# A change to a kernel

A Trainium2 kernel in raw Bass. Each change is traced through the code before it is run; then its result is given, and at the end why.

## The inputs

From the reference program:

~~~python
D_MODEL = 2048
BATCH = 1
SEQ = 256
DEPTH = 2
DEC_BATCH = 8
DEC_SEQ = 1
PAST_LEN = 2048
PAGE_SIZE = 128
N_EVEN = (DEPTH + 1) // 2
N_ODD = DEPTH // 2
EPS = 1e-6
NEG_INF = -1e30
A_HEADS = 16
A_KV_HEADS = 4
A_GROUP = A_HEADS // A_KV_HEADS
HEAD_DIM = 64
A_WIDTH = A_HEADS * HEAD_DIM
A_KV_WIDTH = A_KV_HEADS * HEAD_DIM
WINDOW = 128
SWA_BLOCK = 128
ROPE_THETA = 10000.0
CONV_DIM = D_MODEL // 2
CONV_W = 3
GLA_HEADS = 4
GLA_WIDTH = D_MODEL // 2
GLA_DV = GLA_WIDTH // GLA_HEADS
GLA_DK = GLA_DV // 2
GLA_K_WIDTH = GLA_HEADS * GLA_DK
GLA_RANK = 16
GLA_TAU = 16.0
GLA_CHUNK = 64
POOL_DIM = D_MODEL // 2
POOL_WINDOWS = (2, 4, 8, 16)
POOL_GROUPS = 4
POOL_GDIM = POOL_DIM // POOL_GROUPS
POOL_BUF = 15
D_FF = -(-8 * D_MODEL // (3 * 256)) * 256
EVEN_IN = A_WIDTH + 2 * A_KV_WIDTH + 3 * CONV_DIM
EVEN_OUT = A_WIDTH + CONV_DIM
ODD_IN = 2 * GLA_K_WIDTH + 2 * GLA_WIDTH + GLA_RANK + POOL_DIM
ODD_OUT = GLA_WIDTH + POOL_DIM
~~~

The reference program's inputs, by name, type and shape:

~~~text
x_prompt: float32 [1, 256, 2048]
x_sample: float32 [8, 1, 2048]
cache_swa_k: float32 [1, 8, 128, 4, 64]
cache_swa_v: float32 [1, 8, 128, 4, 64]
state_conv: float32 [1, 8, 2, 1024]
state_gla: float32 [1, 8, 4, 128, 256]
state_pool: float32 [1, 8, 15, 1024]
norm_mix: float32 [2, 2048]
norm_ffn: float32 [2, 2048]
w_in_even: float32 [1, 2048, 4608]
w_out_even: float32 [1, 2048, 2048]
q_norm: float32 [1, 64]
k_norm: float32 [1, 64]
attn_sinks: float32 [1, 16]
conv_w: float32 [1, 3, 1024]
w_in_odd: float32 [1, 2048, 4112]
w_out_odd: float32 [1, 2048, 2048]
w_alpha_up: float32 [1, 16, 512]
b_alpha: float32 [1, 512]
gla_out_norm: float32 [1, 256]
w_pool: float32 [1, 4, 256, 256]
pool_scale: float32 [1, 1024]
w_gate: float32 [2, 2048, 5632]
w_up: float32 [2, 2048, 5632]
w_down: float32 [2, 5632, 2048]
~~~

## The kernel

This version passes the check below. Parts that the changes do not touch are left out, as marked.

~~~python
from contextlib import ExitStack
import numpy as np
import concourse.bass as bass
from concourse import mybir
F32 = mybir.dt.float32
F32R = mybir.dt.float32r
BF16 = mybir.dt.bfloat16
I32 = mybir.dt.int32
ALU = mybir.AluOpType
ACT = mybir.ActivationFunctionType
AX = mybir.AxisListType.X
P = 128
D = 2048
TP, NB = 256, 8
T = TP + NB
KC = D // P
FF = 5632
FC = FF // P
HD, NH, NKV, GRP = 64, 16, 4, 4
PAST = 2048
EPS = 1e-6
GH, GDK, GDV = 4, 128, 256
# ... lines 23 to 28 left out
AHEAD = 3
IN_UNITS = KC // 2
EVEN_GROUPS = 9
ATT = 31
U_EVEN = 0
U_OUT_E = U_EVEN + EVEN_GROUPS * IN_UNITS
U_FFN0 = U_OUT_E + 4 * IN_UNITS
GU_ITERS = FF // COLS
DN_UNITS = FC // 2
U_DN0 = U_FFN0 + GU_ITERS * 2 * IN_UNITS
U_ODD = U_DN0 + 4 * DN_UNITS
U_OUT_O = U_ODD + 8 * IN_UNITS + 2
# ... lines 41 to 43 left out
G_EVEN = 4
G_OUT_E = G_EVEN + EVEN_GROUPS
G_FFN0 = G_OUT_E + 4
G_DN0 = G_FFN0 + 2 * GU_ITERS
G_ODD = G_DN0 + 4
G_OUT_O = G_ODD + 9
G_FFN1 = G_OUT_O + 4
G_DN1 = G_FFN1 + 2 * GU_ITERS
V_MIX, V_FFN, V_CONV, V_PSC, V_BAL, V_GLA, V_Q, V_K = 0, 32, 64, 88, 96, 100, 102, 103
# ... lines 53 to 91 left out
    return np.ascontiguousarray(np.concatenate(rows, axis=0).T)
def decoder_step(nc, a, o):
# ... lines 94 to 97 left out
    with ctx:
# ... lines 99 to 101 left out
        def put(name, shape, at, dt=F32):
# ... lines 103 to 119 left out
        acc4, sq4 = sqs[:, 0, :, :], sqs[:, 1, :, :]
# ... lines 121 to 196 left out
        ps = ctx.enter_context(nc.psum_tensor("ps", [P, 8, 512], F32))
# ... lines 198 to 202 left out
        units_done = sem("units_done")
        tile_done = sem("tile_done")
        evac_t = sem("evac_t")
        evac_g = sem("evac_g")
# ... lines 207 to 209 left out
        sq_done = sem("sq_done")
        acc_sum = sem("acc_sum")
        acc_done = sem("acc_done")
# ... lines 213 to 230 left out
        dv = sem("dv")
# ... lines 232 to 243 left out
        sc_done = sem("sc_done")
# ... lines 245 to 324 left out
        y_ok = sem("y_ok")
        d_y = sem("d_y")
        def at_turn(eng, i, step, first):
            if i is None:
                return first
            return i * step + first if isinstance(i, int) else eng.snap(i * step + first)
# ... lines 331 to 338 left out
        def split_hi(act, n, i=None, step=0, up=None):
            if beyond(n, i, step):
                return
            landed = at_turn(act, i, 16 * step // RING, 16 * (n // RING + 1))
            if up is not None:
                up = at_turn(act, i, up[1], up[0])
            free = at_turn(act, i, step, n - RING + 1)
# ... lines 346 to 348 left out
            if n >= RING:
                act.wait_ge(units_done, free)
# ... lines 351 to 353 left out
        def split_lo(dve, n, i=None, step=0):
            if beyond(n, i, step):
                return
            dve.wait_ge(hi_done, at_turn(dve, i, step, n + 1))
            for dst, src, hi in zip(pieces(wlo, n, True), pieces(raw, n), pieces(whi, n, True)):
                ins = dve.tensor_tensor(dst, src, hi.bitcast(F32), ALU.subtract)
            ins.then_inc(lo_done, 1)
        block = ctx.enter_context(nc.Block())
        @block.sync
        def _(sp):
            def load(n, w, row, col, i=None, step=0, up=None):
                p = P if up is None else HD
                src = [w[r:r + 2 * p, :].rearrange("(k p) n -> p k n", p=p)[:, :, bass.ds(col, COLS)] for r in (row, up or row)]
                if n >= RING:
                    sp.wait_ge(lo_done, at_turn(sp, i, step, n - RING + 1))
# ... lines 369 to 380 left out
            with sp.Fori(0, 2, 1) as i:
                for g, base in enumerate((2560, 3584, 1536)):
                    col = sp.snap(i * COLS + base)
                    for j in range(IN_UNITS):
                        load(n0 + IN_UNITS * g + j, w_even, 2 * P * j, col, i=i, step=3 * IN_UNITS)
            with sp.Fori(0, 2, 1) as i:
                for h in range(2):
                    col = i * (2 * COLS) + COLS * h
                    for j in range(IN_UNITS):
                        n = U_OUT_E + IN_UNITS * h + j
                        if j not in ATTN_UNITS:
                            load(n, w_out_e, 2 * P * OUT_E_ORDER[j], col, i=i, step=2 * IN_UNITS)
# ... lines 393 to 395 left out
                        load(n, w_out_e, lower, col if lower else (i * 2 + h) * COLS, i=i, step=2 * IN_UNITS, up=lower + 4 * HD)
            def ffn(layer, n_gu, n_dn):
                with sp.Fori(0, GU_ITERS, 1) as i:
                    col = sp.snap(i * COLS)
                    for h, w in enumerate((a["w_gate"][layer], a["w_up"][layer])):
                        for j in range(IN_UNITS):
                            load(n_gu + IN_UNITS * h + j, w, 2 * P * j, col, i=i, step=2 * IN_UNITS)
                with sp.Fori(0, 2, 1) as i:
                    for h in range(2):
                        col = i * (2 * COLS) + COLS * h
                        for j in range(DN_UNITS):
                            load(n_dn + DN_UNITS * h + j, a["w_down"][layer], 2 * P * j, col, i=i, step=2 * DN_UNITS)
            ffn(0, U_FFN0, U_DN0)
            n = U_ODD
            for base in ODD_COLS:
                if base is None:
# ... lines 412 to 417 left out
                else:
                    for j in range(IN_UNITS):
                        load(n, w_odd, 2 * P * j, base)
                        n += 1
            assert n == U_OUT_O
            with sp.Fori(0, 2, 1) as i:
                for h in range(2):
                    col = i * (2 * COLS) + COLS * h
                    for j in range(IN_UNITS):
                        row = 2 * P * OUT_O_ORDER[j]
                        load(U_OUT_O + IN_UNITS * h + j, w_out_o, row, col if row else (i * 2 + h) * COLS, i=i, step=2 * IN_UNITS)
            ffn(1, U_FFN1, U_DN1)
        @block.tensor
        def _(pe):
            def unit(n, yhi, ylo, k0, bank, first, last, i=None, step=0, taken=None, single=False):
                pe.wait_ge(lo_done, at_turn(pe, i, step, n + 1))
                s = n % RING
                for t in range(4):
                    if taken is not None and t < 3:
                        pe.wait_ge(evac_t, taken[0] + t)
                    if taken is not None and t == 3:
                        pe.wait_ge(evac_g, taken[1])
# ... lines 440 to 446 left out
                mm.then_inc(units_done, 1)
            def norm_sum(m):
                if m == 0:
                    pe.wait_ge(acc_done, 3)
                    chunks = 4
                else:
                    pe.wait_ge(acc_sum, m)
                    chunks = 1
                for t in range(chunks):
                    mm = pe.matmul(ps[:, 4, 0:T], ones[:, :], acc4[:, t, :], start=t == 0, stop=t == chunks - 1)
                mm.then_inc(ss_done, 1)
            def input_T(g):
                pe.wait_ge(d_x[g], 16)
                if g:
                    pe.wait_ge(evac_g, g)
# ... lines 462 to 486 left out
            def qk_sum(q, n):
# ... lines 488 to 494 left out
                for t in range(n):
                    mm = pe.matmul(ps[:, 4 + t, 0:T], blk, sq4[:, t, :], start=True, stop=True)
                mm.then_inc(qss, 1)
            def qk_rot(q, c0, n):
                pe.wait_ge(qnorm, q + 1)
                for t in range(n):
                    mm = pe.matmul(ps[:, 4 + t, 0:T], rot, qk[:, c0 + t, :], start=True, stop=True)
# ... lines 502 to 585 left out
            for u in range(EVEN_GROUPS * IN_UNITS):
# ... lines 587 to 595 left out
                if u == 5:
                    pe.wait_ge(evac_g, 4)
# ... lines 598 to 602 left out
                for q, (c0, n) in enumerate(((0, 4), (4, 4), (8, 2))):
                    if u == IN_UNITS * q + 8:
                        qk_sum(q, n)
                    if u == IN_UNITS * q + 13:
                        qk_rot(q, c0, n)
                if u == 30:
                    kv_T()
                i, at = divmod(u - ATT, 4)
                if at == 0 and 1 <= i <= 8:
                    attend(i - 1)
                if at == 0 and 0 <= i < 8:
                    scores(i)
                if at == 3 and 0 <= i < 8:
# ... lines 616 to 629 left out
            def out_proj(U, G, order, tiles, even):
                with pe.Fori(0, 2, 1) as i:
                    for h in range(2):
                        for j in range(IN_UNITS):
                            if j == 0:
                                pe.wait_ge(evac_g, at_turn(pe, i, 2, G - 1) if h == 0 else at_turn(pe, i, 2, G))
                            if h == 1 and j == 0:
                                if even:
                                    pe.wait_ge(ct_ok, 2)
                                else:
                                    pe.wait_ge(ostd, 1)
                            if even and h == 0 and j in (0, 2):
                                pe.wait_ge(conv_l, 1 + j // 2)
                            if even and h == 0 and j == 3:
                                pe.wait_ge(o_done, 9)
                            if not even and h == 0 and j in (0, 2):
                                pe.wait_ge(pml, 4 + 2 * j)
                            if not even and h == 0 and j in (4, 6):
                                pe.wait_ge(ocl, j // 2 - 1)
                            taken = None
                            if h == 0 and j == 0:
                                taken = (tiles - 2, at_turn(pe, i, 1, G))
                            unit(U + IN_UNITS * h + j, yh, yl, 2 * order[j], 4 * h, j == 0, j == IN_UNITS - 1,
                                 i=i, step=2 * IN_UNITS, taken=taken)
            def ffn(layer, U, G, m):
                def gate_up(i, peeled):
                    for h in range(2):
                        for j in range(IN_UNITS):
                            if j == 0:
                                pe.wait_ge(evac_g, at_turn(pe, i, 2, G - 1 + h))
                            if peeled and h == 0:
                                pe.wait_ge(xl_done, 4 * m + j // 2 + 1)
                            if peeled and h == 1 and j == 0:
                                pe.wait_ge(rstd_done, m + 1)
                            unit(U + IN_UNITS * h + j, xh, xl, 2 * j, 4 * h, j == 0, j == IN_UNITS - 1,
                                 i=i, step=2 * IN_UNITS)
                            if peeled and h == 0 and j == 5:
                                pe.wait_ge(evac_g, G)
                                norm_sum(m)
                gate_up(None, True)
                with pe.Fori(1, GU_ITERS, 1) as i:
                    gate_up(i, False)
                U2, G2 = U + 2 * IN_UNITS * GU_ITERS, G + 2 * GU_ITERS
                hid = GU_ITERS * (layer + 1)
                with pe.Fori(0, 2, 1) as i:
                    for h in range(2):
                        for j in range(DN_UNITS):
                            if j == 0:
                                pe.wait_ge(evac_g, at_turn(pe, i, 2, G2 - 1 + h))
# ... lines 679 to 682 left out
                            if layer == 1 and j == 0:
                                pe.wait_ge(y_ok, at_turn(pe, i, 2, 2))
                            unit(U2 + DN_UNITS * h + j, hh, hl, 2 * j, 4 * h, j == 0, j == DN_UNITS - 1,
                                 i=i, step=2 * DN_UNITS)
                            if layer == 1 and (h, j) in ((1, 2), (1, DN_UNITS - 1)):
                                k = 0 if j == 2 else 1
                                stage = (gbuf, ubuf)[k]
                                pe.wait_ge(evac_g, at_turn(pe, i, 2, G2 + k + 1))
# ... lines 691 to 696 left out
            out_proj(U_OUT_E, G_OUT_E, OUT_E_ORDER, 3 * EVEN_GROUPS, True)
            ffn(0, U_FFN0, G_FFN0, 1)
            def gate_rank():
                pe.wait_ge(evac_g, G_ODD + 2)
# ... lines 701 to 704 left out
            def att():
                pe.wait_ge(kd_ok, 1)
                pe.wait_ge(zb_ok, 1)
                for h in range(GH):
                    for n in range(NCH):
                        r = CH * (n % 2)
                        q = 2 * h + n // 2
                        mm = pe.matmul(ps[r:r + CH, 4, q * CH:(q + 1) * CH], sq4[:, h, n * CH:(n + 1) * CH],
# ... lines 713 to 722 left out
            def v_T(half):
                pe.wait_ge(evac_g, G_ODD + 4 + half)
# ... lines 725 to 744 left out
            def gla_out(h):
# ... lines 746 to 751 left out
                for e in range(2):
                    for n in range(NCH):
                        r, q = CH * (n % 2), n // 2
                        out = ps[:, 4 if n % 2 == 0 else 7, e * P + q * CH:e * P + (q + 1) * CH]
                        c0 = h * GDV + e * P
                        mm = pe.matmul(out, vtok[r:r + CH, q, c0:c0 + P], attS[r:r + CH, 2 * h + q, :],
# ... lines 758 to 797 left out
            def pool_T(half, part):
                pe.wait_ge(evac_g, G_ODD + 6 + half)
# ... lines 800 to 820 left out
            def out_sum():
# ... lines 822 to 824 left out
                for h in range(GH):
                    for e in range(2):
                        q = 2 * (h % 2) + e
                        mm = pe.matmul(ps[:, 4 + h, 0:T], ones[:, :], (sq4 if h < 2 else acc4)[:, q, :], start=e == 0, stop=e == 1)
                mm.then_inc(oss, 1)
            tiles_before = 3 * EVEN_GROUPS
            for q, (col, s0) in enumerate(zip(ODD_COLS, ODD_FIRST)):
                G = G_ODD + q
                units = IN_UNITS if col is not None else 2
                for j in range(units):
                    s = s0 + j
                    n = U_ODD + s
                    if col is None:
# ... lines 838 to 844 left out
                        mm.then_inc(units_done, 1)
                    else:
                        if q == 0:
                            pe.wait_ge(xl_done, 8 + j // 2 + 1)
                        if q == 0 and j == 0:
                            pe.wait_ge(evac_g, G - 1)
                        if q == 2 and j == 0:
                            pe.wait_ge(evac_g, G)
                        unit(n, xh, xl, 2 * j, 0, j == 0, j == IN_UNITS - 1, single=True,
                             taken=(tiles_before - 2, G) if q > 2 and j == 0 else None)
                    if s == 5:
                        pe.wait_ge(evac_g, G_ODD)
# ... lines 857 to 890 left out
            out_proj(U_OUT_O, G_OUT_O, OUT_O_ORDER, tiles_before, False)
            ffn(1, U_FFN1, G_FFN1, 3)
        @block.scalar
        def _(act):
            steps = [0]
            def own(ins):
                steps[0] += 1
                ins.then_inc(ac, 1)
                act.wait_ge(ac, steps[0])
# ... lines 900 to 903 left out
            def norm_prep(m, g, G, base, i=None):
                taken = at_turn(act, i, 2, G + 1)
                added = 3 * m + max(g - 1, 0) if i is None else at_turn(act, i, 1 + g, 3 * m)
                c0 = 4 * g
                act.wait_ge(evac_g, taken)
                if i is not None or g > 1:
                    act.wait_ge(acc_done, added)
                c = c0 if i is None else act.snap(i * 8 + c0)
                for t in range(4):
                    ins = act.activation(xh[:, c0 + t, :] if i is None else xh[:, bass.ds(c + t, 1), :],
                                         x[:, c0 + t, :] if i is None else x[:, bass.ds(c + t, 1), :], ACT.Copy,
                                         scale=vec[:, base + c0 + t:base + c0 + t + 1] if i is None
                                         else vec[:, bass.ds(c + base + t, 1)])
                ins.then_inc(xh_done, 1)
                slot = slice(min(g, 1), min(g, 1) + 1) if i is None or g else bass.ds(i, 1)
                act.activation(sqs[:, slot, :, :].rearrange("p o c t -> p (o c t)"),
                               (x[:, c0:c0 + 4, :] if i is None else x[:, bass.ds(c, 4), :]).rearrange("p c t -> p (c t)"),
                               ACT.Square).then_inc(sq_done, 1)
            def inverse_root(r, v, sums, count):
                own(act.activation(r, sums, ACT.Ln, scale=1.0 / count, bias=eps[:, :]))
                act.activation(r, r, ACT.Exp, scale=-0.5)
                return act.activation(v, sums, ACT.Identity, scale=1.0 / count, bias=eps[:, :])
            def root(m):
                act.wait_ge(ss_done, m + 1)
                inverse_root(seed[:, :], acc4[:, 0, :], ps[:, 4, 0:T], D).then_inc(std_done, 1)
            split_hi(act, 0)
            act.wait_ge(d_vec, 16)
            norm_prep(0, 0, 0, V_MIX)
            split_hi(act, 1)
            norm_prep(0, 1, 1, V_MIX)
# ... lines 934 to 974 left out
            for u in range(EVEN_GROUPS * IN_UNITS):
                n = U_EVEN + u + AHEAD
                split_hi(act, n)
                if u == 0:
                    norm_prep(0, 2, 2, V_MIX)
# ... lines 980 to 983 left out
                if u == 2:
                    norm_prep(0, 3, 3, V_MIX)
# ... lines 986 to 995 left out
                if u in (10, 11, 12, 13):
                    r, p = divmod(u - 10, 2)
                    src = a["attn_sinks"][0, 8 * p + 4 * r:8 * p + 4 * r + 4].unsqueeze(1).unsqueeze(2)
                    at = HD * r + 32 * p
                    act.dma_start(sink_col[at:at + 32, :], src.broadcast_to([4, NB, 1])).then_inc(d_sink, 16)
# ... lines 1001 to 1008 left out
                for q, (c0, nq) in enumerate(((0, 4), (4, 4), (8, 2))):
                    if u == IN_UNITS * q + 7:
                        act.wait_ge(evac_g, G_EVEN + q + 1)
                        if q:
                            act.wait_ge(qnorm, q)
                        act.activation(sq4[:, 0:nq, :], qk[:, c0:c0 + nq, :], ACT.Square).then_inc(qsq, 1)
                    if u == IN_UNITS * q + 9:
                        act.wait_ge(qss, q + 1)
                        inverse_root(ubuf[:, 0:nq, :], sq4[:, 0:nq, :], ps[:, 4:4 + nq, 0:T], HD).then_inc(qstd, 1)
# ... lines 1018 to 1033 left out
                i, at = divmod(u - ATT, 4)
                if at == 0 and 1 <= i <= 8:
                    out_hi(i - 1)
                if at == 0 and 0 <= i < 8:
                    exps(i)
                if at == 3 and 0 <= i < 8:
# ... lines 1040 to 1058 left out
            def out_proj(U, G, m, base, split_rows):
                with act.Fori(0, 2, 1) as i:
                    for h in range(2):
                        for j in range(IN_UNITS):
                            n = U + IN_UNITS * h + j + AHEAD
                            up = (16 * (h + 1), 32) if split_rows and (j + AHEAD) in ATTN_UNITS else None
                            split_hi(act, n, i=i, step=2 * IN_UNITS, up=up)
                        norm_prep(m, h, G + h, base, i=i)
            def ffn(layer, U, G, m):
                def gate_up(i, peeled):
                    for k in range(2 * IN_UNITS):
                        split_hi(act, U + k + AHEAD, i=i, step=2 * IN_UNITS)
                        if peeled and k == 5:
                            root(m)
                        if k == IN_UNITS - 1:
                            act.wait_ge(evac_g, at_turn(act, i, 2, G + 1))
                            act.activation(gbuf[:, :, :], gbuf[:, :, :], ACT.Silu).then_inc(silu_done, 1)
                    act.wait_ge(h_ready, at_turn(act, i, 1, 11 * layer + 1))
                    dst = hh[:, 0:4, :] if i is None else hh[:, bass.ds(act.snap(i * 4), 4), :]
                    act.activation(dst, ubuf[:, :, :], ACT.Copy).then_inc(hh_done, 1)
                gate_up(None, True)
                with act.Fori(1, GU_ITERS, 1) as i:
                    gate_up(i, False)
                U2, G2 = U + 2 * IN_UNITS * GU_ITERS, G + 2 * GU_ITERS
                if layer == 0:
                    with act.Fori(0, 2, 1) as i:
                        for h in range(2):
                            for j in range(DN_UNITS):
                                split_hi(act, U2 + DN_UNITS * h + j + AHEAD, i=i, step=2 * DN_UNITS)
                            norm_prep(2, h, G2 + h, V_MIX + KC, i=i)
                    return
                def rows_out(i, k):
                    col = at_turn(act, i, 2 * COLS, COLS * k)
# ... lines 1092 to 1094 left out
                    act.activation(sq4[:, :, :].rearrange("p a t -> p (a t)")[:, 0:2 * COLS], psf[:, 2048 * k:2048 * k + 2 * COLS], ACT.Copy)
                    act.activation(acc4[0:NB, :, :].rearrange("p a t -> p (a t)")[:, 0:COLS], ps[0:NB, 4 * k + 2, :], ACT.Copy).then_inc(y_ok, 1)
                    act.wait_ge(y_ok, 2 * i + k + 3)
                    act.dma_start(y_prompt[0].rearrange("(q p) d -> p q d", q=2)[:, :, bass.ds(col, COLS)],
                                  sq4[:, :, :].rearrange("p a t -> p (a t)")[:, 0:2 * COLS].rearrange("p (q d) -> p q d", q=2)
                                  ).then_inc(d_y, 16)
                    act.dma_start(y_sample.rearrange("b s d -> (b s) d")[:, bass.ds(col, COLS)],
                                  acc4[0:NB, :, :].rearrange("p a t -> p (a t)")[:, 0:COLS]).then_inc(d_y, 16)
                for i in range(2):
                    for k in range(2 * DN_UNITS):
                        split_hi(act, U2 + k + AHEAD, i=i, step=2 * DN_UNITS)
                        if k == DN_UNITS + 2:
                            rows_out(i, 0)
                    rows_out(i, 1)
            out_proj(U_OUT_E, G_OUT_E, 1, V_FFN, True)
# ... lines 1110 to 1112 left out
            act.wait_ge(evac_g, G_ODD)
            act.wait_ge(units_done, U_ODD)
# ... lines 1115 to 1144 left out
            for s in range(U_OUT_O - U_ODD):
                split_hi(act, U_ODD + s + AHEAD)
                if s == 5:
                    root(2)
                if s == 11:
                    act.wait_ge(zb_ok, 1)
                    own(act.activation(sq4[:, :, :], acc4[:, :, :], ACT.Abs))
                if s == 12:
                    own(act.activation(sq4[:, :, :], sq4[:, :, :], ACT.Exp, scale=-1.0))
                    act.activation(sq4[:, :, :], sq4[:, :, :], ACT.Ln, bias=ones[:, 0:1]).then_inc(ln_ok, 1)
                if s == 15:
                    act.wait_ge(b_ok, 1)
                    act.activation(acc4[:, :, :], gbuf[:, :, :], ACT.Exp, scale=1.0 / 16)
                    act.activation(sq4[:, :, :], gbuf[:, :, :], ACT.Exp, scale=-1.0 / 16).then_inc(eb_ok, 1)
# ... lines 1159 to 1198 left out
                for half in range(2):
# ... lines 1200 to 1216 left out
                    if s == 57 + 8 * half:
                        act.wait_ge(evac_g, G_ODD + 8 + half)
# ... lines 1219 to 1222 left out
                if s == 56:
                    act.wait_ge(so_ps, 16)
                    own(act.activation(oF[:, :, TP:T], ps[:, 7, 0:64].rearrange("p (c b) -> p c b", c=8), ACT.Copy))
                if s == 57:
                    act.wait_ge(kd_ok, 1)
                    act.activation(sq4, oF[:, 0:4, :], ACT.Square)
                    act.activation(acc4, oF[:, 4:8, :], ACT.Square).then_inc(osq, 1)
# ... lines 1230 to 1232 left out
            out_proj(U_OUT_O, G_OUT_O, 3, V_FFN + KC, False)
# ... lines 1234 to 1252 left out
        def _(dve):
            steps = [0]
            def own(ins):
                steps[0] += 1
                ins.then_inc(dv, 1)
                dve.wait_ge(dv, steps[0])
            def norm_rest(r, c0, base, i=None):
                dve.wait_ge(xh_done, at_turn(dve, i, 2, r + 1))
                c = c0 if i is None else dve.snap(i * 8 + c0)
                for t in range(4):
                    at = slice(c0 + t, c0 + t + 1) if i is None else bass.ds(c + t, 1)
# ... lines 1264 to 1269 stand in the diff
                return dve.scalar_tensor_tensor(out, scratch, 1.5, r, ALU.add, ALU.mult)
            def norm_factor(m):
                dve.wait_ge(std_done, m + 1)
                refine(seed[:, :], acc4[:, 0, :], acc4[:, 1, :], rstd[:, :]).then_inc(rstd_done, 1)
                dve.wait_ge(rstd_done, m + 1)
            def take(G, dst, scale, tiles=4, done=None):
                for t in range(tiles):
                    if t == 3:
                        dve.wait_ge(units_done, done)
                    else:
                        dve.wait_ge(tile_done, take.tiles + t + 1)
                    ins = dve.tensor_tensor(dst(t), ps[:, t, 0:T], scale, ALU.mult)
                    ins.then_inc(evac_g if t == tiles - 1 else evac_t, 1)
# ... lines 1283 to 1285 left out
            def take_input(g):
                dve.wait_ge(head_done, g + 1)
                dve.tensor_copy(x[:, 4 * g:4 * g + 4, :], ps[:, 4:8, 0:T]).then_inc(evac_g, 1)
            take_input(0)
            split_lo(dve, 0)
            norm_rest(0, 0, V_MIX)
            take_input(1)
            split_lo(dve, 1)
            norm_rest(1, 4, V_MIX)
            split_lo(dve, 2)
# ... lines 1296 to 1298 left out
            def row_max(i):
# ... lines 1300 to 1302 left out
                own(dve.reduce_max(small[:, b:b + 4], psf[:, 4 * 512:4 * 512 + 4 * nk].rearrange("p (g k) -> p g k", g=4), AX))
                own(dve.scalar_tensor_tensor(small[:, b + 4:b + 8], small[:, b:b + 4], -HD ** -0.5,
                                             nsink_row[:, 4 * kv:4 * kv + 4], ALU.mult, ALU.min))
                dve.tensor_tensor(small[:, b + 8:b + 12], small[:, b + 4:b + 8], sink_row[:, 4 * kv:4 * kv + 4],
                                  ALU.add).then_inc(negm_done, 1)
            def normalise(i):
# ... lines 1309 to 1311 left out
                own(dve.tensor_tensor(small[:, b + 12:b + 16], small[:, b + 12:b + 16], small[:, b + 16:b + 20], ALU.add))
                own(dve.reciprocal(small[:, b + 20:b + 24], small[:, b + 12:b + 16]))
                dve.tensor_tensor(prob[:, i % 2, :, 0:nk], prob[:, i % 2, :, 0:nk],
                                  small[:, b + 20:b + 24].unsqueeze(2).broadcast_to([P, GRP, nk]), ALU.mult).then_inc(pn_done, 1)
            def out_lo(i):
                q, kv, p, r, nk = item(i)
                dve.wait_ge(oh_done, i + 1)
                at = (slice(r, r + HD), slice(4 * p, 4 * p + 4), slice(q * P, (q + 1) * P))
                dve.tensor_tensor(yl[at], ps[r:r + HD, 6, :].rearrange("p (g t) -> p g t", g=4), yh[at].bitcast(F32),
                                  ALU.subtract).then_inc(o_done, 1)
            def conv(h, j):
                for t in range(4):
                    w = vec[:, V_CONV + 8 * j + 4 * h + t:V_CONV + 8 * j + 4 * h + t + 1]
                    for dst, src in ((gbuf[:, t, 0:TP], conv_in[:, t, j:j + TP]),
                                     (gbuf[:, t, TP:T], conv_in[:, t, 258 + NB * j:266 + NB * j])):
                        if j == 0:
                            ins = dve.tensor_scalar(dst, src, w, None, ALU.mult)
                        else:
                            ins = dve.scalar_tensor_tensor(dst, src, w, dst, ALU.mult, ALU.add)
                own(ins)
            for u in range(EVEN_GROUPS * IN_UNITS):
                done = U_EVEN + u + 1
# ... lines 1334 to 1339 stand in the diff
                    take_input(2)
                    norm_rest(2, 8, V_MIX)
                if u == 2:
                    take_input(3)
                    norm_rest(3, 12, V_MIX)
                if u == 16:
                    dve.wait_ge(d_sink, 16 * 5)
                    dve.wait_ge(d_vec, 16)
                    dve.wait_ge(evac_g, 4)
# ... lines 1349 to 1351 left out
                    dve.tensor_tensor(dg[:, :], ident[:, 0:HD], ident[:, HD:P], ALU.add)
                    own(dve.memset(conv_in[:, :, 0:2], 0.0))
                    own(dve.memset(qd[:, :, :, :, :], 0.0))
                if j == IN_UNITS - 1:
                    if g < 3:
                        take(G_EVEN + g, lambda t: qk[:, 4 * g + t, :] if 4 * g + t < 10 else vF[:, t - 2, :], rstd[:, :], done=done)
                    else:
                        h, part = divmod(g - 3, 3)
                        if part == 0:
                            take(G_EVEN + g, lambda t: gbuf[:, t, :], rstd[:, :], done=done)
                        elif part == 1:
                            take(G_EVEN + g, lambda t: ubuf[:, t, :], rstd[:, :], done=done)
                            dve.wait_ge(evac_g, G_EVEN + g + 1)
# ... lines 1365 to 1371 left out
                        else:
                            take(G_EVEN + g, lambda t: ubuf[:, t, :], rstd[:, :], done=done)
                if j == IN_UNITS - 1:
                    split_lo(dve, U_EVEN + u + AHEAD)
                for h in range(2):
                    if u == (48, 71)[h]:
                        dve.wait_ge(evac_g, G_EVEN + 6 + 3 * h)
# ... lines 1379 to 1386 left out
                for q, (c0, n) in enumerate(((0, 4), (4, 4), (8, 2))):
                    cs = slice(c0, c0 + n)
                    gain = vec[:, V_Q:V_Q + 1] if q < 2 else vec[:, V_K:V_K + 1]
                    if u == IN_UNITS * q + 10:
                        dve.wait_ge(qstd, q + 1)
                        own(refine(ubuf[:, 0:n, :], sq4[:, 0:n, :], gbuf[:, 0:n, :], ubuf[:, 0:n, :]))
                        dve.scalar_tensor_tensor(qk[:, cs, :], qk[:, cs, :], gain, ubuf[:, 0:n, :], ALU.mult, ALU.mult).then_inc(qnorm, 1)
                    if u == IN_UNITS * q + 13:
# ... lines 1395 to 1398 left out
                        own(dve.tensor_tensor(qk[:, cs, :], qk[:, cs, :], cos, ALU.mult))
                        dve.tensor_tensor(qk[:, cs, :], qk[:, cs, :], gbuf[:, 0:n, :], ALU.add).then_inc(qk_ready, 1)
                        dve.wait_ge(qk_ready, q + 1)
                i, at = divmod(u - ATT, 4)
                if at == 0 and 1 <= i <= 8:
                    out_lo(i - 1)
                if at == 0 and 0 <= i < 8:
                    row_max(i)
                if at == 1 and 0 <= i < 8:
# ... lines 1408 to 1414 left out
                if u == 63:
                    for p in range(2):
                        k = qk[:, 8 + p, TP:T].unsqueeze(1).broadcast_to([P, 4, NB])
                        ins = dve.tensor_tensor(prod[:, 32 * p:32 * p + 32].rearrange("p (c b) -> p c b", c=4),
                                                qk[:, 4 * p:4 * p + 4, TP:T], k, ALU.mult)
                    ins.then_inc(prod_ok, 1)
                if u == 65:
                    dve.wait_ge(sR_done, 1)
                    own(dve.reduce_max(small[:, 48:49], ps[:, 5, 0:P + 1], AX))
                    own(dve.scalar_tensor_tensor(small[:, 49:50], small[:, 48:49], -HD ** -0.5, nsink_col[:, :], ALU.mult, ALU.min))
                    dve.tensor_tensor(small[:, 50:51], small[:, 49:50], sink_col[:, :], ALU.add).then_inc(nS_done, 1)
                if u == 66:
                    dve.wait_ge(eS_done, 1)
                    own(dve.tensor_tensor(small[:, 51:52], small[:, 51:52], small[:, 52:53], ALU.add))
                    own(dve.reciprocal(small[:, 53:54], small[:, 51:52]))
                    own(dve.tensor_scalar(pS[:, 0:P + 1], pS[:, 0:P + 1], small[:, 53:54], None, ALU.mult))
                    dve.tensor_scalar(dg[:, :], dg[:, :], pS[:, P:P + 1], None, ALU.mult).then_inc(pS_ok, 1)
                if u == 68:
                    dve.wait_ge(pvS, 1)
                    dve.wait_ge(pTS_ok, 1)
                    for p in range(2):
                        v = vF[:, p, TP:T].unsqueeze(1).broadcast_to([P, 4, NB])
                        ins = dve.tensor_tensor(prod[:, 32 * p:32 * p + 32].rearrange("p (c b) -> p c b", c=4),
                                                pTS[:, P + 32 * p:P + 32 * p + 32].rearrange("p (c b) -> p c b", c=4), v, ALU.mult)
                    own(ins)
                    for r in range(2):
                        rows = slice(HD * r, HD * (r + 1))
                        mine = ps[rows, 7, 0:P].rearrange("p (q b r c) -> p q r c b", q=2, b=NB, r=2)[:, :, r, :, :]
                        sums = prod[rows, :].rearrange("p (q c b) -> p q c b", q=2, c=4)
                        ins = dve.tensor_tensor(sums, mine, sums, ALU.add)
                    ins.then_inc(oS_ok, 1)
                if u == 69:
                    dve.wait_ge(oh_done, 9)
# ... lines 1448 to 1473 stand in the diff
                            dve.wait_ge(units_done, at_turn(dve, i, 2 * IN_UNITS, U + IN_UNITS))
                            dve.tensor_tensor(gbuf[:, :, :], ps[:, 0:4, 0:T], scale, ALU.mult).then_inc(evac_g, 1)
                    dve.wait_ge(units_done, at_turn(dve, i, 2 * IN_UNITS, U + 2 * IN_UNITS))
                    dve.tensor_tensor(ubuf[:, :, :], ps[:, 4:8, 0:T], scale, ALU.mult).then_inc(evac_g, 1)
                    evac_g_then = at_turn(dve, i, 2, G + 2)
                    silu_done_then = at_turn(dve, i, 1, it + 1)
                    dve.wait_ge(evac_g, evac_g_then)
                    dve.wait_ge(silu_done, silu_done_then)
                    dve.tensor_tensor(ubuf[:, :, :], ubuf[:, :, :], gbuf[:, :, :], ALU.mult).then_inc(h_ready, 1)
                    at = slice(0, 4) if i is None else bass.ds(dve.snap(i * 4), 4)
                    dve.wait_ge(hh_done, at_turn(dve, i, 1, it + 1))
                    dve.tensor_tensor(hl[:, at, :], ubuf[:, :, :], hh[:, at, :].bitcast(F32), ALU.subtract).then_inc(hid_done, 1)
                gate_up(None, True)
# ... lines 1487 to 1500 stand in the diff
                        for j in range(DN_UNITS):
                            split_lo(dve, U2 + DN_UNITS * h + j + AHEAD, i=i, step=2 * DN_UNITS)
                        c = 8 * i + 4 * h
                        stage = (gbuf, ubuf)[h]
                        dve.wait_ge(units_done, U2 + DN_UNITS * (2 * i + h + 1))
                        if i:
# ... lines 1507 to 1513 stand in the diff
            def gla_states(h):
                dve.wait_ge(dl_ps, h + 1)
                if h >= 2:
                    dve.wait_ge(go_ps, h - 1)
                    dve.wait_ge(d_go[h % 2], 16)
                own(dve.tensor_copy(st[:, h % 2, 0, :], ps[:, 5, 0:GDV]))
                for n in range(1, NCH):
                    ins = dve.scalar_tensor_tensor(st[:, h % 2, n, :], st[:, h % 2, n - 1, :],
                                                   acc4[:, h, CH * n + CH - 1:CH * n + CH],
                                                   ps[:, 5 + n % 2, (n // 2) * GDV:(n // 2 + 1) * GDV], ALU.mult, ALU.add)
                    if n < NCH - 1:
                        own(ins)
                ins.then_inc(st_ok, 1)
            def dec_state(q):
# ... lines 1528 to 1530 left out
                for k in range(2):
                    h = 2 * hp + k
                    ins = dve.scalar_tensor_tensor(sgl[:, q % 4, k, :], sgl[:, q % 4, k, :], acc4[:, h, TP + b:TP + b + 1],
                                                   ps[:, 5 + q % 2, k * GDV:(k + 1) * GDV], ALU.mult, ALU.add)
                ins.then_inc(sg_ok, 1)
            def window_means(g):
# ... lines 1537 to 1546 left out
                dve.scalar_tensor_tensor(dmix[:, :, 16:TP], sm[:, :, 16:TP], 1.0 / w, u[:, :, 16:TP], ALU.mult, ALU.subtract)
                dve.tensor_tensor(dmix[:, :, 0:16], sm[:, :, 0:16], cnt, ALU.mult)
                own(dve.reduce_sum(small[:, 0:16].rearrange("p (c b) -> p c b", c=2),
                                   ext[:, cp:cp + 2, 271:399].rearrange("p c (b j) -> p c b j", b=NB)[:, :, :, 16 - w:16], AX))
                dve.tensor_tensor(dmix[:, :, 0:16], dmix[:, :, 0:16], u[:, :, 0:16], ALU.subtract)
                dve.scalar_tensor_tensor(dmix[:, :, TP:T], small[:, 0:16].rearrange("p (c b) -> p c b", c=2), 1.0 / w, new,
                                         ALU.mult, ALU.subtract).then_inc(dmix_ok, 1)
            for s in range(U_OUT_O - U_ODD):
                done = U_ODD + s + 1
# ... lines 1556 to 1561 stand in the diff
                    take(G_ODD, lambda t: qg[:, t, :], rstd[:, :], done=done)
                if q == 1:
                    dve.wait_ge(units_done, done)
                    dve.tensor_tensor(zr[:, :], ps[0:16, 0, 0:T], rstd[0:16, :], ALU.mult).then_inc(evac_g, 1)
                if q == 2:
                    take(G_ODD + 2, lambda t: kg[:, t, :], rstd[:, :], done=done)
                if q in (3, 4):
                    if q == 4:
                        dve.wait_ge(vt_ps, 1)
                    take(G_ODD + q, lambda t: vf[:, t, :], rstd[:, :], done=done)
                if q in (5, 6):
# ... lines 1573 to 1575 left out
                    for t in range(4):
                        if t == 3:
                            dve.wait_ge(units_done, done)
# ... lines 1579 to 1581 left out
                        dve.tensor_tensor(ext[:, t, 286:399:16], ps[:, t, TP:T], rstd[:, TP:T], ALU.mult
                                          ).then_inc(evac_g if t == 3 else evac_t, 1)
                    take.tiles += 3
                if q in (7, 8):
                    take(G_ODD + q, lambda t: gbuf[:, t, :], rstd[:, :], done=done)
                if q is not None:
                    split_lo(dve, U_ODD + s + AHEAD)
                if s == 10:
                    dve.wait_ge(gk_ps, 1)
                    for h in range(GH):
                        ins = dve.tensor_scalar(acc4[:, h, :], ps[:, 4 + h, 0:T], vec[:, V_BAL + h:V_BAL + h + 1], None, ALU.add)
# ... lines 1593 to 1596 left out
                if s == 13:
                    dve.wait_ge(ln_ok, 1)
                    dve.wait_ge(zb_ok, 1)
                    own(dve.scalar_tensor_tensor(acc4[:, :, :], acc4[:, :, :], 0.0, sq4[:, :, :], ALU.min, ALU.subtract))
                if s == 14:
                    dve.wait_ge(d0_ok, 3)
                    flat = [z[:, :, :].rearrange("p h t -> p (h t)") for z in (gbuf, d0, acc4)]
                    dve.tensor_tensor_scan(flat[0], flat[1], flat[2], 0.0, ALU.mult, ALU.add).then_inc(b_ok, 1)
                if s == 17:
                    scale = GDK ** -0.5
                    dve.wait_ge(eb_ok, 1)
                    dve.wait_ge(evac_g, G_ODD + 3)
                    dve.wait_ge(b_ok, 1)
                    own(dve.tensor_scalar(qsamp[:, :, :], qg[:, :, TP:T], scale, None, ALU.mult))
                    dve.scalar_tensor_tensor(qg[:, :, :], qg[:, :, :], scale, acc4[:, :, :], ALU.mult, ALU.mult)
                    dve.tensor_tensor(sq4[:, :, :], kg[:, :, :], sq4[:, :, :], ALU.mult).then_inc(kd_ok, 1)
# ... lines 1613 to 1640 left out
                if s == 59:
                    dve.wait_ge(ostd, 1)
                    dve.wait_ge(go_ok, 4)
                    own(refine(vf[:, :, :], ubuf[:, :, :], sq4, vf[:, :, :]))
                if 0 <= s - 40 < 16:
                    dec_state(s - 40)
                for half in range(2):
# ... lines 1648 to 1656 left out
                    if s == 60 + 2 * half:
                        for t in range(4):
                            c = 4 * half + t
                            ins = dve.scalar_tensor_tensor(oF[:, c, :], oF[:, c, :], vec[:, V_GLA + c % 2:V_GLA + c % 2 + 1],
                                                           vf[:, c // 2, :], ALU.mult, ALU.mult)
                        own(ins)
                    hs = slice(4 * half, 4 * half + 4)
                    if s == (61, 65)[half]:
                        dve.wait_ge(sg_silu, half + 1)
                        dve.tensor_tensor(oF[:, hs, :], oF[:, hs, :], gbuf[:, :, :], ALU.mult).then_inc(oc_ok, 1)
                    if s == (63, 65)[half]:
# ... lines 1668 to 1674 stand in the diff
            steps = [0]
            def own(ins):
# ... lines 1677 to 1700 stand in the diff
            pool.wait_ge(ms_done, 2)
            pool.memset(d0[:, :, 0:TP:CH], 0.0).then_inc(d0_ok, 2)
            pool.memset(d0[:, :, TP:T], 0.0).then_inc(d0_ok, 1)
            def window_sums(g):
                w, cp = WIN[g], 2 * (g % 2)
                pool.wait_ge(evac_g, G_ODD + 6 + g // 2)
                pool.wait_ge(pad_ok, 1)
                pool.wait_ge(b_ok, 1)
                if g:
                    pool.wait_ge(dmix_ok, g)
                src = ext[:, cp:cp + 2, 0:PB + TP]
                k, n, lvl = 1, PB + TP, 0
                while k < w:
                    n -= k
                    dst = tree[:, lvl, :, 0:n]
                    ins = pool.tensor_tensor(dst, src[:, :, 0:n], src[:, :, k:k + n], ALU.add)
                    k *= 2
                    if k < w:
                        own(ins)
                    src, lvl = dst, 1 - lvl
# ... lines 1721 to 1727 stand in the diff
        "w_gate", "w_up", "w_down"]
_OUTS = [(1, TP, D), (NB, 1, D), (1, 1, P, NKV, HD), (1, 1, P, NKV, HD), (1, 1, 2, 1024), (1, 1, GH, GDK, GDV),
         (1, 1, PB, 1024), (1, NB, P, NKV, HD), (1, NB, P, NKV, HD), (1, NB, 2, 1024), (1, NB, GH, GDK, GDV),
         (1, NB, PB, 1024)]
def kernel(**inputs):
    import concourse.bacc as bacc
    from concourse.bass_utils import run_bass_kernel_spmd
    arrays = {n: np.ascontiguousarray(inputs[n]) for n in _INS}
    arrays["consts"] = constants()
# ... lines 1737 to 1743 left out
~~~

## The check

Each version is built for the chip and then run in the instruction-level simulator with its race detector on. The run must end, and the outputs must be finite and agree with the reference within bounds. A version can fail by a data race, a semaphore race, a deadlock, NaN or inf, wrong values, a read of memory that it has not written, or a refusal by the build. The simulator fills memory that was never written with NaN and refuses most reads of bytes that still belong to an earlier tile.

## Change 1, to the kernel above

~~~diff
--- before.py
+++ after.py
@@ -1264,6 +1264,15 @@
                     g = vec[:, base + c0 + t:base + c0 + t + 1] if i is None else vec[:, bass.ds(c + base + t, 1)]
                     ins = dve.scalar_tensor_tensor(xl[:, at, :], x[:, at, :], g, xh[:, at, :].bitcast(F32), ALU.mult, ALU.subtract)
                 ins.then_inc(xl_done, 1)
+            def add_squares(m, g):
+                dve.wait_ge(sq_done, 4 * m + g + 1)
+                if g > 1:
+                    dve.wait_ge(acc_done, 3 * m + g - 1)
+                dve.tensor_tensor(acc4, acc4, sq4, ALU.add).then_inc(acc_done, 1)
+                if g == 3 and m:
+                    dve.wait_ge(acc_done, 3 * m + 3)
+                    own(dve.tensor_tensor(acc4[:, 0:2, :], acc4[:, 0:2, :], acc4[:, 2:4, :], ALU.add))
+                    dve.tensor_tensor(acc4[:, 0, :], acc4[:, 0, :], acc4[:, 1, :], ALU.add).then_inc(acc_sum, 1)
             def refine(r, v, scratch, out):
                 own(dve.tensor_tensor(scratch, r, r, ALU.mult))
                 own(dve.scalar_tensor_tensor(scratch, scratch, -0.5, v, ALU.mult, ALU.mult))
@@ -1334,6 +1343,10 @@
                 g, j = divmod(u, IN_UNITS)
                 if j < IN_UNITS - 1:
                     split_lo(dve, U_EVEN + u + AHEAD)
+                if u == 0:
+                    dve.wait_ge(y_ok, 2)
+                if u in (0, 2, 4):
+                    add_squares(0, u // 2 + 1)
                 if u == 5:
                     norm_factor(0)
                 if u == 0:
@@ -1448,26 +1461,29 @@
                     dve.wait_ge(oS_ok, 1)
                     dve.tensor_tensor(yl[:, 0:8, TP:T], prod[:, :].rearrange("p (c b) -> p c b", c=8),
                                       yh[:, 0:8, TP:T].bitcast(F32), ALU.subtract).then_inc(o_done, 1)
-            def residual(G, U, c0, i):
-                h = (c0 // 4) % 2
-                c = dve.snap(i * 8 + c0)
-                dve.wait_ge(units_done, at_turn(dve, i, residual.step, U + 1))
-                at = bass.ds(c, 4)
-                dve.tensor_tensor(x[:, at, :], ps[:, 4 * h:4 * h + 4, 0:T], x[:, at, :], ALU.add).then_inc(evac_g, 1)
-            def out_proj(U, G, r0, base):
-                residual.step = 2 * IN_UNITS
-                with dve.Fori(0, 2, 1) as i:
-                    for h in range(2):
-                        for j in range(IN_UNITS):
-                            split_lo(dve, U + IN_UNITS * h + j + AHEAD, i=i, step=2 * IN_UNITS)
-                        residual(G + h, U + IN_UNITS * (h + 1) - 1, 4 * h, i)
-                        norm_rest(r0 + h, 4 * h, base, i=i)
+            def residual(done, q):
+                h = q % 2
+                dve.wait_ge(units_done, done)
+                dve.tensor_tensor(x[:, 4 * q:4 * q + 4, :], ps[:, 4 * h:4 * h + 4, 0:T], x[:, 4 * q:4 * q + 4, :],
+                                  ALU.add).then_inc(evac_g, 1)
+            def down(U, units, m, base):
+                for q in range(4):
+                    for j in range(units):
+                        split_lo(dve, U + units * q + j + AHEAD)
+                        if q > 1 and j == 2:
+                            add_squares(m, q - 1)
+                    residual(U + units * (q + 1), q)
+                    norm_rest(4 * m + q, 4 * q, base)
+            def out_proj(U, m, base):
+                down(U, IN_UNITS, m, base)
             def ffn(layer, U, G, m):
                 scale = rstd[:, :].unsqueeze(1).broadcast_to([P, 4, T])
                 it = 11 * layer
                 def gate_up(i, peeled):
                     for k in range(2 * IN_UNITS):
                         split_lo(dve, U + k + AHEAD, i=i, step=2 * IN_UNITS)
+                        if peeled and k == 2:
+                            add_squares(m, 3)
                         if peeled and k == 5:
                             norm_factor(m)
                         if k == IN_UNITS - 1:
@@ -1487,14 +1503,8 @@
                 with dve.Fori(1, GU_ITERS, 1) as i:
                     gate_up(i, False)
                 U2, G2 = U + 2 * IN_UNITS * GU_ITERS, G + 2 * GU_ITERS
-                residual.step = 2 * DN_UNITS
                 if layer == 0:
-                    with dve.Fori(0, 2, 1) as i:
-                        for h in range(2):
-                            for j in range(DN_UNITS):
-                                split_lo(dve, U2 + DN_UNITS * h + j + AHEAD, i=i, step=2 * DN_UNITS)
-                            residual(G2 + h, U2 + DN_UNITS * (h + 1) - 1, 4 * h, i)
-                            norm_rest(8 + h, 4 * h, V_MIX + KC, i=i)
+                    down(U2, DN_UNITS, 2, V_MIX + KC)
                     return
                 for i in range(2):
                     for h in range(2):
@@ -1507,7 +1517,7 @@
                             dve.wait_ge(y_ps, 2)
                         dve.tensor_tensor(stage[:, :, :], ps[:, 4 * h:4 * h + 4, 0:T], x[:, c:c + 4, :],
                                           ALU.add).then_inc(evac_g, 1)
-            out_proj(U_OUT_E, G_OUT_E, 4, V_FFN)
+            out_proj(U_OUT_E, 1, V_FFN)
             ffn(0, U_FFN0, G_FFN0, 1)
             take.tiles = 3 * EVEN_GROUPS
             group_end = {s0 + (IN_UNITS if c is not None else 2) - 1: q for q, (c, s0) in enumerate(zip(ODD_COLS, ODD_FIRST))}
@@ -1556,6 +1566,8 @@
                 q = group_end.get(s)
                 if q is None:
                     split_lo(dve, U_ODD + s + AHEAD)
+                if s == 2:
+                    add_squares(2, 3)
                 if s == 5:
                     norm_factor(2)
                 if q == 0:
@@ -1668,7 +1680,7 @@
                         dve.wait_ge(och, half + 1)
                         dve.wait_ge(oc_ok, half + 1)
                         dve.tensor_tensor(yl[:, hs, :], oF[:, hs, :], yh[:, hs, :].bitcast(F32), ALU.subtract).then_inc(ocl, 1)
-            out_proj(U_OUT_O, G_OUT_O, 12, V_FFN + KC)
+            out_proj(U_OUT_O, 3, V_FFN + KC)
             ffn(1, U_FFN1, G_FFN1, 3)
         @block.gpsimd
         def _(pool):
@@ -1677,24 +1689,10 @@
                 steps[0] += 1
                 ins.then_inc(pl, 1)
                 pool.wait_ge(pl, steps[0])
-            def add_squares(m):
-                for g in range(1, 4):
-                    pool.wait_ge(sq_done, 4 * m + g + 1)
-                    if g > 1:
-                        pool.wait_ge(acc_done, 3 * m + g - 1)
-                    pool.tensor_tensor(acc4, acc4, sq4, ALU.add).then_inc(acc_done, 1)
-                if m == 0:
-                    return
-                pool.wait_ge(acc_done, 3 * m + 3)
-                own(pool.tensor_tensor(acc4[:, 0:2, :], acc4[:, 0:2, :], acc4[:, 2:4, :], ALU.add))
-                pool.tensor_tensor(acc4[:, 0, :], acc4[:, 0, :], acc4[:, 1, :], ALU.add).then_inc(acc_sum, 1)
             pool.memset(eps[:, :], EPS).then_inc(ms_done, 1)
             pool.memset(ones[:, :], 1.0).then_inc(ms_done, 1)
             pool.wait_ge(ms_done, 2)
             pool.memset(small[:, :], 0.0).then_inc(y_ok, 2)
-            add_squares(0)
-            add_squares(1)
-            add_squares(2)
             pool.wait_ge(evac_g, G_ODD)
             pool.wait_ge(units_done, U_ODD)
             own(pool.memset(d0[:, :, :], 1.0))
@@ -1721,7 +1719,6 @@
                 ins.then_inc(tree_ok, 1)
             for g in range(4):
                 window_sums(g)
-            add_squares(3)
 _INS = ["x_prompt", "x_sample", "cache_swa_k", "cache_swa_v", "state_conv", "state_gla", "state_pool",
         "norm_mix", "norm_ffn", "w_in_even", "w_out_even", "q_norm", "k_norm", "attn_sinks", "conv_w",
         "w_in_odd", "w_out_odd", "w_alpha_up", "b_alpha", "gla_out_norm", "w_pool", "pool_scale",
~~~

### Trace

1. The diff, hunk by hunk.
 - DVE gains `add_squares(m, g)`: waits `sq_done`, `acc_done`; adds `sq4` into `acc4`; at `g == 3 and m` folds `acc4` and bumps `acc_sum`.
 - Even loop: `wait_ge(y_ok, 2)` at u 0, then `add_squares(0, 1..3)` at u 0, 2, 4.
 - `residual`/`out_proj` on DVE become an unrolled `down`, with `add_squares(m, 1)` and `(m, 2)` at q 2 and 3, j 2; peeled `gate_up` calls `add_squares(m, 3)` at k 2.
 - The layer 0 down projection uses `down(U2, DN_UNITS, 2, V_MIX + KC)`; `residual.step` goes.
 - Calls become `out_proj(U_OUT_E, 1, V_FFN)` and `out_proj(U_OUT_O, 3, V_FFN + KC)`.
 - Odd loop: `add_squares(2, 3)` at s 2.
 - Pool loses `add_squares` and its four calls.

2. Unrolled indices. The old residual waited for `units_done` at U + units*(h+1) + i*2*units; the new one waits for `U + units * (q + 1)` with q = 2i+h. For out_proj: U+8, U+16, U+24, U+32 both ways. Old `norm_rest(r0 + h, 4 * h, base, i=i)` waited for `xh_done` at 2i + r0 + h + 1, r0 = 4, 8, 12; new `4 * m + q` + 1 is the same (m=1: 5, 6, 7, 8). Chunks: 8i+4h = 4q. The gain column `base + c0 + t` peaks at V_FFN+KC+15 = 63, just below V_CONV = 64. PSUM stays banks 4h..4h+3 with h = q % 2. Identical numbers.

3. Does unrolled `split_lo` address the same slot? Its wait is `hi_done >= n + 1` with the true n. The loop form named n for trip 0 and advanced by 16 or 44. The loop could only be right if the slot repeats at those steps, so a true n selects the same slot. The last trips of the layer 0 down name U_ODD to U_ODD+2, ordinary weight units (the rank unit is group 1). The bodies of `pieces` and `beyond` are left out, but true n is how the even and odd loops already call them.

4. Deadlock at start-up. ACT runs `norm_prep(0, 0)` and `(0, 1)` before its loop, so `sq_done` reaches 2. DVE at u 0: `split_lo(3)`, `y_ok >= 2` (Pool memset, which waits only on Pool's own `ms_done`), `sq_done >= 2`, add, `acc_done` = 1. Only then `take_input(2)`. ACT's `norm_prep(0, 2)` wants `evac_g` 3 and `acc_done` 1: both come. At u 2: `sq_done >= 3`, `acc_done >= 1`, add, 2; `take_input(3)`; ACT's `norm_prep(0, 3)` wants `acc_done` 2. At u 4: `sq_done >= 4`, giving 3. `norm_sum(0)` wants 3; DVE asks for `std_done` only at u 5. No cycle.

5. Deadlock in `down`, m = 1. ACT's counts: `at_turn(act, i, 1 + g, 3 * m)` gives 3, 3, 4, 5 for q 0..3. DVE at q 2, j 2 wants `sq_done >= 6`; ACT's q 1 Square needs only evac of q 1 and `acc_done` 3, and stands before the q 2 splits in ACT's order. That add gives `acc_done` 4, before `norm_rest` q 2 needs ACT's `norm_prep` q 2. At q 3, `sq_done >= 7` and `acc_done >= 4`, giving 5, which q 3's Square wants. Peeled k 2: `sq_done >= 8`, `acc_done >= 5`, giving 6, then `acc_sum` = 1. PE's `norm_sum(1)` after unit j 5 wants `acc_sum` 1; DVE's `norm_factor(1)` is at k 5, after this. Splitting ahead by three units lets PE finish unit 5 first: `split_lo` for it was issued at k 2, before the add. Closed.

6. m = 2 and 3. For m = 2, ends at `sq_done` 12, `acc_done` 9, `acc_sum` 2; s 2 precedes `norm_factor(2)` at s 5. ACT's q 3 wants `acc_done` 8, supplied inside `down`. m = 3 is as m = 1, ending at 16, 12, 3. The omitted ACT lines before the odd loop stay open, but its printed waits, `evac_g` G_ODD and `units_done` U_ODD, need nothing after DVE's residual q 3 except PE units whose halves were already split.

7. Is `own` safe in the new places? It counts in Python, so a hardware loop would break it. `down` is Python-unrolled, the even and odd loops are Python ranges, and `gate_up(None, True)` is outside the Fori. Counts rise once per emitted instruction.

8. Same-engine hazards. The Trainium skill's VectorE page says DRAIN does not make a same-engine read-after-write safe. Each later add waits `acc_done` of the previous one; the fold waits `acc_done >= 3m+3`; its first half is `own`ed before `acc4[:, 0, :]` + `acc4[:, 1, :]`. `refine` next touches `acc4` after `std_done`, which follows `acc_sum`, PE and ACT. ACT refills `sq4` only after the matching `acc_done`, and the first Square into `acc4` is covered by the later `sq_done`, ACT being strict FIFO on the skill's PSUM page.

9. What ordering went with Pool's block? Formerly `acc_done` also published Pool's memsets of `ones` and `eps`, read by `norm_sum` and `root`. Now `acc_done` comes from DVE. Does anything still order those memsets? Pool waits `ms_done >= 2` before the memset that raises `y_ok`, and DVE waits `y_ok >= 2` before the first add; PE's `acc_done >= 3` and ACT's `ss_done` inherit it. The new wait exists to carry that chain. ACT's later `y_ok` bumps in `rows_out` come long after evacuations by DVE, so only Pool can satisfy it.

10. Pool now reaches `evac_g >= G_ODD` without waiting `sq_done` 12. Could `d0` memsets overtake readers of its bytes? DVE's q 3 evacuation follows `sq_done` 11 and every DVE predecessor, and `units_done >= U_ODD` covers PE. What is lost is only ACT's q 3 `xh`/`sqs` work and the last fold, on buffers still live there. The allocation lines are left out, so aliasing of `d0` cannot be fully read. After `window_sums` no Pool work followed the deleted `add_squares(3)`; `rows_out` reuse of `sq4`/`acc4` is behind `root(3)`.

11. Operands: fp32 SBUF adds, both inputs from partition 0, same shapes as on Pool; the rest of the tree keeps no use of `residual.step` in printed lines. VectorE sums match Pool's fp32 sums in order, so values agree.

12. Weighing: counts match, no cycle appears, and no unordered access shows. The riskiest point is the loss of Pool's ordering of `ones` and `eps`, closed by `dve.wait_ge(y_ok, 2)`. Remaining doubt lies in the omitted aliasing of `d0`. A pass is forecast.

Verdict before the run: it passes the check (chance of passing: 87 in 100).

### Result

The version passed the check. It also gave the right result on a Trainium2 chip.

## Why change 1 passed

A near version failed with a data race:

~~~text
RaceCondition: Single-core race (core 0)
WRITE(small_68) without proper synchronization with prior op WRITE(small_68) which is Pool instruction #7, but this WRITE is only synchronized with Pool instructions through #6.
Prior Instruction I-15531 :  PL Memset out=[dt.float32@small_68_set:[[64, 128], [1, 64]]] mode=Const constant=0  update:S[y_ok]+=2
Current Instruction I-13866 : DVE TensorReduce wait:S[sc_done]>=1 out=[dt.float32@small_68_set:[[64, 128], [1, 4]]] in=[dt.float32@ps_set+2048:[[4096, 128], [128, 4], [1, 128]]] op=AluOpType.max axis=AxisListType.X  update:S[dv]++1
~~~

From that version to this one:

~~~diff
--- before.py
+++ after.py
@@ -1344,4 +1344,6 @@
                 if j < IN_UNITS - 1:
                     split_lo(dve, U_EVEN + u + AHEAD)
+                if u == 0:
+                    dve.wait_ge(y_ok, 2)
                 if u in (0, 2, 4):
                     add_squares(0, u // 2 + 1)
~~~

The change takes the square sums off Pool, and with them an ordering that no removed line names. Pool still runs `pool.memset(small[:, :], 0.0).then_inc(y_ok, 2)`. In the passing kernel before the change, Pool's `add_squares(0)` stood after that memset, and its `acc_done` increments reached DVE through PE's `norm_sum(0)`, ACT's `root` and `std_done`. DVE's first writes to `small` were therefore behind the memset.

After the change `acc_done` comes from DVE and by itself no longer orders anything behind Pool's memset. `row_max(0)`, at u = 31, writes `small[:, b:b + 4]` by `reduce_max`. The near version lacked only the `y_ok` wait, and its message names exactly this pair: Pool's Memset of `small`, which does `S[y_ok]+=2`, and the DVE TensorReduce waiting on `sc_done`, synchronized with Pool only "through #6" while the memset is #7.

`dve.wait_ge(y_ok, 2)` at u = 0 restores the edge. The memset alone supplies 2, and ACT's increments in `rows_out` come much later. The rule comes from the message and the code: two writes of the same bytes on different engines need a semaphore path. Whether the near version would go wrong on a chip was not run.

The trace in hindsight. Step 9 decided it: it found the right line, but for the wrong buffer. "The new wait exists to carry that chain", meaning `ones` and `eps`, is false: the race without it is on `small`, which the memset raising `y_ok` writes and `row_max` rewrites. Step 12 repeats this with "the loss of Pool's ordering of `ones` and `eps`". The message reports Pool synchronized through #6, so those earlier memsets were likely ordered in left-out lines.

The counts in steps 2 to 6 recount correctly. Step 3 rested on the left-out `pieces` and `beyond`, step 6 on left-out ACT lines, and step 10 on the left-out allocation of `d0`. The simulator pass settles these for the checker; on the chip one right result is known.

To carry over. When work moves off an engine, list every earlier write on that engine's queue that the removed increments also ordered, here the Pool memset of `small`, and find the wait that now orders each against its next access on another engine.
